# A change to a kernel

A Trainium2 kernel in Tile for eight cores. Each change is traced through the code before it is run; then its result is given, and at the end why.

## The inputs

From the reference program:

~~~python
D_MODEL = 2048
BATCH = 1
SEQ = 512
DEPTH = 1
GRID_W = 64
CTX_LEN = 256
N_MIXERS = 4
NORM_EPS = 1e-6
D_FF = 4 * D_MODEL
N_ADA = 6
FNO_GROUPS = 4
GMLP_CHUNK = 128
GMLP_HEADS = 16
GMLP_WIDTH = D_MODEL
DIFF_HEADS = 8
DIFF_HEAD_DIM = D_MODEL // DIFF_HEADS // 2
DIFF_BLOCK_Q = 128
ROPE_THETA = 10000.0
GLA_HEADS = 4
GLA_DK = D_MODEL // 2
GLA_DV = D_MODEL
GLA_DK_HEAD = GLA_DK // GLA_HEADS
GLA_DV_HEAD = GLA_DV // GLA_HEADS
GLA_GATE_RANK = 16
GLA_TAU = 16.0
GLA_CHUNK = 64
GLA_IN = 2 * GLA_DK + 2 * GLA_DV + 2 * GLA_GATE_RANK
kernel_name = 'hybrid_interleaved_fourier_gmlp_diffattn_gla_dit'
_drawn_inputs = setup_float32
def setup_float32(seed: int = 0) -> dict:
    key = jax.random.key(0)
    keys = iter(jax.random.split(key, 32))
    f32 = jnp.float32
    d = D_MODEL
    def nrm(shape, scale):
        return jax.random.normal(next(keys), shape, f32) * scale
    def gain(shape):
        return 1.0 + 0.05 * jax.random.normal(next(keys), shape, f32)
    n_a, n_b, n_c, n_d = (_layer_count(m) for m in range(N_MIXERS))
    return {
        'x': nrm((BATCH, SEQ, d), 1.0),
        'c': nrm((BATCH, d), 1.0),
        'ctx': nrm((BATCH, CTX_LEN, d), 1.0),
        'c_ctx': nrm((d,), 1.0),
        'w_ada': nrm((DEPTH, d, N_ADA * d), 0.5 * d ** -0.5),
        'b_ada': nrm((DEPTH, N_ADA * d), 0.02),
        'g_norm_mix': gain((DEPTH, d)),
        'g_norm_ffn': gain((DEPTH, d)),
        'w_ffn_in': nrm((DEPTH, d, D_FF), d ** -0.5),
        'w_ffn_out': nrm((DEPTH, D_FF, d), D_FF ** -0.5),
        'g_final': gain((d,)),
        'fno_w_out': nrm((n_a, d, d), d ** -0.5),
        'gmlp_w_in': nrm((n_b, d, 2 * GMLP_WIDTH), d ** -0.5),
        'gmlp_ln_g': gain((n_b, GMLP_WIDTH)),
        'gmlp_ln_b': nrm((n_b, GMLP_WIDTH), 0.02),
        'gmlp_w_s': nrm((n_b, GMLP_HEADS, GMLP_CHUNK, GMLP_CHUNK), GMLP_CHUNK ** -0.5),
        'gmlp_b_s': gain((n_b, GMLP_HEADS, GMLP_CHUNK)),
        'gmlp_w_out': nrm((n_b, GMLP_WIDTH, d), GMLP_WIDTH ** -0.5),
        'diff_w_in': nrm((n_c, d, 3 * d), d ** -0.5),
        'diff_lambda': nrm((n_c, 4, DIFF_HEAD_DIM), 0.1),
        'diff_subln_g': gain((n_c, 2 * DIFF_HEAD_DIM)),
        'diff_w_out': nrm((n_c, d, d), d ** -0.5),
        'gla_w_in': nrm((n_d, d, GLA_IN), d ** -0.5),
        'gla_w_gate_up': nrm((n_d, 2, GLA_GATE_RANK, GLA_DK), GLA_GATE_RANK ** -0.5),
        'gla_b_gate': nrm((n_d, 2, GLA_DK), 0.1),
        'gla_norm_g': gain((n_d, GLA_DV_HEAD)),
        'gla_w_out': nrm((n_d, GLA_DV, d), GLA_DV ** -0.5),
    }
def setup_float32(seed=0):
    import zlib
    import numpy as np
    out = dict(_drawn_inputs(seed))
    spreads = {}
    factors = {'g_norm_mix': 4.867, 'g_norm_ffn': 3.326}
    for name, (base, spread) in spreads.items():
        noise = np.random.default_rng([zlib.crc32(name.encode()), seed]).standard_normal(out[name].shape)
        drawn = base * np.exp(spread * noise) if base else spread * noise
        out[name] = jnp.asarray(drawn.astype(out[name].dtype))
    for name, factor in factors.items():
        out[name] = (out[name] * factor).astype(out[name].dtype)
    return out
def setup_inputs():
    return {k: jnp.asarray(v).astype(jnp.bfloat16) for k, v in setup_float32(0).items()}
~~~

## The kernel

This version passes the check below.

~~~python
import numpy as np
import ml_dtypes
import concourse.tile as tile
import concourse.bass as bass
from concourse import mybir
A8 = ("core_a", "core_b", "hbm")
BF = mybir.dt.bfloat16
F32 = mybir.dt.float32
ALU = mybir.AluOpType
ACTF = mybir.ActivationFunctionType
PSUM = bass.MemoryType.PSUM
N = 512
D = 2048
def input_shard_spec():
    return {
        "w_ffn_in": (None, None, A8),
        "w_ffn_out": (None, A8, None),
        "fno_w_out": (None, None, A8),
        "g_norm_mix": (None, A8),
        "g_norm_ffn": (None, A8),
        "g_final": (A8,),
    }
def _tables():
    s = 1.0 / np.sqrt(N)
    n = np.arange(N)[:, None].astype(np.float64)
    kc = np.arange(0, 257)[None, :]
    ks = np.arange(1, 256)[None, :]
    fn = np.concatenate([np.cos(2 * np.pi * ((n * kc) % N) / N), np.sin(2 * np.pi * ((n * ks) % N) / N)], axis=1) * s
    fn = fn.reshape(128, 4 * N)
    c = np.arange(1, 257)[None, :]
    w = np.where(c == 256, 0.5, 1.0)
    l = np.arange(1, 257)[:, None].astype(np.float64)
    wl = np.where(l == 256, 0.5, 1.0)
    gt = np.concatenate([np.cos(2 * np.pi * ((l * c) % N) / N) * w * wl, np.sin(2 * np.pi * ((l * c) % N) / N) * (c != 256) * (l != 256)], axis=1) * s
    gt = gt.reshape(2, 128, N).transpose(1, 0, 2).reshape(128, 2 * N)
    e = np.zeros((128, 2, 4, 8))
    for g in range(4):
        e[:, :, g, 2 * g] = s
    e[127, 1] *= 0.5
    ident = np.eye(128)
    q = np.arange(128) // 2
    rowmap = (q[:, None] // 4 == np.arange(16)[None, :]).astype(np.float32)
    tmask = (q[:, None] % 4 == np.arange(4)[None, :]).astype(np.float32)
    bf = ml_dtypes.bfloat16
    em = np.concatenate([e.reshape(128, 64), ident], axis=1).astype(bf)
    return fn.astype(bf), gt.astype(bf), em, np.concatenate([rowmap, tmask], axis=1)
def kernel(tc, ins, outs):
    nc = tc.nc
    V, S, T, GP, SP = nc.vector, nc.scalar, nc.tensor, nc.gpsimd, nc.sync
    groups = [list(range(8))]
    fn_np, gt_np, em_np, st_np = _tables()
    fn_d = nc.inline_tensor(fn_np, name="fn_tab")
    gt_d = nc.inline_tensor(gt_np, name="gt_tab")
    em_d = nc.inline_tensor(em_np, name="em_tab")
    st_d = nc.inline_tensor(st_np, name="st_tab")
    pid = SP.partition_id()
    h = pid % 2
    g512 = (pid // 2) * 512
    offA = g512 + 128 * h
    offB = g512 + ((1 + pid) % 2) * 128 + 256
    own = 256 * pid
    pidT = T.partition_id()
    hT = pidT % 2
    offT = (pidT // 2) * 512 + 128 * hT
    wada = ins["w_ada"][0].rearrange("(p j) (s c) -> p j s c", p=128, s=6)
    bada = ins["b_ada"][:, :].rearrange("o (s c) -> o s c", s=6)
    x2d = ins["x"][0]
    inst = {}
    from contextlib import ExitStack
    with ExitStack() as st_:
        sb = st_.enter_context(tc.tile_pool(name="sb", bufs=1))
        ps = st_.enter_context(tc.tile_pool(name="ps", bufs=1, space=PSUM))
        hst = ExitStack()
        hd = hst.enter_context(tc.tile_pool(name="hd", bufs=1))
        est = ExitStack()
        e1 = est.enter_context(tc.tile_pool(name="e1", bufs=1))
        def bank(i, shape, dt=F32, nm="acc"):
            return ps.tile(shape, dt, name=f"{nm}", tag=f"b{i}")
        wa1 = hd.tile([128, 16, 2, 256], BF, name="wa1")
        wga1 = hd.tile([128, 16, 256], BF, name="wga1")
        wsc2 = hd.tile([128, 16, 256], BF, name="wsc2")
        wf = hd.tile([128, 2, 2, 4, 256], BF, name="wf")
        w00 = hd.tile([1, 4, 256], BF, name="w00")
        fn = e1.tile([128, 4, N], BF, name="fn")
        gt = hd.tile([128, 2, N], BF, name="gt")
        xst = e1.tile([128, 1024], BF, name="xst")
        stt = e1.tile([128, 20], F32, name="stt")
        xA = e1.tile([128, 4, 129], BF, name="xA")
        xB = e1.tile([128, 4, 128], BF, name="xB")
        xo = sb.tile([128, 4, 256], BF, name="xo")
        gmix = hd.tile([1, 256], BF, name="gmix")
        gffn = hd.tile([1, 256], BF, name="gffn")
        c_sb = sb.tile([128, 16], BF, name="c_sb")
        em = sb.tile([128, 192], BF, name="em")
        brow = sb.tile([1, 6, 256], BF, name="brow")
        gfin = sb.tile([1, 256], BF, name="gfin")
        wsh2 = sb.tile([128, 16, 256], BF, name="wsh2")
        wga2 = sb.tile([128, 16, 256], BF, name="wga2")
        wi = sb.tile([128, 16, 1024], BF, name="wi")
        rsg = sb.tile([128, 4], F32, name="rsg")
        adaR = sb.tile([4, 8, 256], BF, name="adaR")
        ag1 = sb.tile([128, 8, N], BF, name="ag1")
        ag1e = sb.tile([8, 257], BF, name="ag1e")
        ssg = sb.tile([8, N], BF, name="ssg")
        h2g = [sb.tile([128, 8, N], BF, name=f"h2g{j}") for j in range(2)]
        shg = sb.tile([128, 8, 2], BF, name="shg")
        rr = [sb.tile([128, 8, 256], BF, name=f"rr{t}") for t in range(4)]
        yg = [sb.tile([128, 8, 129], F32, name=f"yg{t}") for t in range(4)]
        shared = [rsg, adaR, ag1, ag1e, ssg, h2g[0], h2g[1], shg] + rr + yg
        with tc.collective(replica_groups=groups, shared_outs=[t[:] for t in shared], sems=16) as cc, \
                tc.manual_schedule():
            semi = iter(cc.sems)
            def after(d, i):
                tc.add_manual_dep(d.ins, i.ins.name, mybir.DependencyInfo(mybir.DependencyClass.Sync, mybir.DependencyReason.DATA), reason="order of loads")
            def bcast(out, in_, **kw):
                sem = next(semi)
                inc = cc.remote_dma_broadcast_einops(out, in_, remote_sem=sem, **kw)
                cc.wait_inc(sem, inc, acquire=[out])
            bulk = []
            def load(out, in_, gate=None):
                d = SP.dma_start(out=out, in_=in_)
                total = 0
                for prev, size in reversed(bulk):
                    total += size
                    if total >= 3 << 18:
                        after(d, prev)
                        break
                if gate is not None:
                    after(d, gate)
                bulk.append((d, 2 * int(np.prod(out.shape))))
            xv = x2d.rearrange("(p t) c -> p t c", t=4)
            S.dma_start(out=xst[:], in_=x2d.rearrange("r (h c) -> (r h) c", h=2)[bass.ds(128 * S.partition_id(), 128), :])
            S.dma_start(out=c_sb[:], in_=ins["c"][0].rearrange("(p j) -> p j", p=128))
            S.dma_start(out=stt[:], in_=st_d[:, :])
            S.dma_start(out=gmix[:], in_=ins["g_norm_mix"][:, :])
            S.dma_start(out=em[:], in_=em_d[:, :])
            load(xA[:], xv[:, :, bass.ds(offA, 129)])
            load(xB[:], xv[:, :, bass.ds(offB, 128)])
            def load_a1(q):
                for s_i in range(2):
                    load(wa1[:, 4 * q:4 * q + 4, s_i], wada[:, 4 * q:4 * q + 4, s_i, bass.ds(own, 256)])
            load_a1(0)
            load(fn[:], fn_d[:, :].rearrange("p (t k) -> p t k", t=4))
            SP.dma_start(out=brow[:], in_=bada[:, :, bass.ds(own, 256)])
            for q in range(1, 4):
                load_a1(q)
            load(gt[:], gt_d[:, :].rearrange("p (t k) -> p t k", t=2))
            wfv = ins["fno_w_out"][0].rearrange("(g l) c -> l g c", g=4)
            load(wf[:, 1, 0], wfv[384:512])
            load(wf[:, 1, 1], wfv[256:384])
            load(wf[:, 0, 0], wfv[1:129])
            load(wf[:, 0, 1], wfv[129:257])
            SP.dma_start(out=w00[:], in_=wfv[0:1])
            for w_t, s_i in ((wga1, 2), (wsc2, 4)):
                for q in range(2):
                    load(w_t[:, 8 * q:8 * q + 8], wada[:, 8 * q:8 * q + 8, s_i, bass.ds(own, 256)])
                if s_i == 2:
                    load(xo[:], x2d.rearrange("(t p) c -> p t c", p=128)[:, :, bass.ds(own, 256)])
                    SP.dma_start(out=gffn[:], in_=ins["g_norm_ffn"][:, :])
                    SP.dma_start(out=gfin[:], in_=ins["g_final"][:].rearrange("(o c) -> o c", o=1))
            one = sb.tile([1, 1], BF, name="one")
            V.memset(one[:], 1.0)
            onesr = sb.tile([1, 128], BF, name="onesr")
            V.memset(onesr[:], 1.0)
            onesc = sb.tile([128, 1], BF, name="onesc")
            V.memset(onesc[:], 1.0)
            ones8 = sb.tile([8, 128], BF, name="ones8")
            V.memset(ones8[:], 1.0)
            epsc = sb.tile([128, 1], F32, name="epsc")
            V.memset(epsc[:], 1e-6)
            sc = sb.tile([128, 16], BF, name="sc")
            S.activation(sc[:], c_sb[:], ACTF.Silu)
            junk = e1.tile([128, 1024], BF, name="junk")
            ss0 = e1.tile([128, 1], F32, name="ss0")
            V.scalar_tensor_tensor(junk[:], xst[:], 1.0, xst[:], ALU.mult, ALU.mult, accum_out=ss0[:])
            ss4 = e1.tile([128, 4], F32, name="ss4")
            V.tensor_scalar(ss4[:], stt[:, 16:20], ss0[:], None, ALU.mult)
            pst = bank(4, [16, 4], nm="pst")
            T.matmul(pst[:], lhsT=stt[:, 0:16], rhs=ss4[:], start=True, stop=True)
            ssl = hd.tile([16, 4], F32, name="ssl")
            V.tensor_copy(ssl[:], pst[:])
            bcast(rsg[:], ssl[:], repeat="R p f -> S (R p) f")
            rs = hd.tile([128, 4], F32, name="rs")
            S.activation(rs[:], rsg[:], ACTF.Sqrt, scale=1.0 / D, bias=epsc[:])
            V.reciprocal(rs[:], rs[:])
            xAr = e1.tile([128, 4, 129], BF, name="xAr")
            xBr = e1.tile([128, 4, 128], BF, name="xBr")
            for t in range(4):
                V.tensor_scalar(xAr[:, t], xA[:, t], rs[:, t:t + 1], None, ALU.mult)
                S.activation(xBr[:, t], xB[:, t, ::-1], ACTF.Copy, scale=rs[:, t:t + 1])
            pu = bank(0, [128, N], nm="pu")
            pv = bank(1, [128, N], nm="pv")
            pe = bank(2, [1, 257], nm="pe")
            prow = bank(3, [1, N], nm="prow")
            for t in range(4):
                T.matmul(pu[:], lhsT=xAr[:, t, 1:129], rhs=fn[:, t], start=t == 0, stop=t == 3)
            for t in range(4):
                T.matmul(pv[:], lhsT=xBr[:, t], rhs=fn[:, t], start=t == 0, stop=t == 3)
            for t in range(4):
                T.matmul(pe[:], lhsT=xAr[:, t, 0:1], rhs=fn[:, t, 0:257], start=t == 0, stop=t == 3)
            for j in range(16):
                T.matmul(prow[:], lhsT=sc[:, j:j + 1], rhs=wa1[:, j].rearrange("p s c -> p (s c)"), start=j == 0, stop=False)
            T.matmul(prow[:], lhsT=one[:], rhs=brow[:, 0:2].rearrange("o s c -> o (s c)"), start=False, stop=True)
            arow = e1.tile([1, 4, 256], BF, name="arow")
            V.scalar_tensor_tensor(arow[:, 1], prow[:, 256:512], 1.0, gmix[:], ALU.add, ALU.mult)
            S.activation(arow[:, 0], prow[:, 0:256], ACTF.Copy)
            V.tensor_copy(arow[:, 3], arow[:, 1, ::-1])
            S.activation(arow[:, 2], prow[:, 255::-1], ACTF.Copy)
            bcast(adaR[:], arow[:], repeat="R p a f -> S (p a) R f")
            aR = adaR[:].rearrange("a r f -> a (r f)")
            pcol = bank(4, [128, 6], nm="pcol")
            T.matmul(pcol[:, 0:2], lhsT=aR[:, bass.ds(offT + 1, 128)], rhs=em[0:4, 64:66], start=True, stop=True)
            T.matmul(pcol[:, 2:4], lhsT=aR[:, bass.ds(offT + 256, 128)], rhs=em[0:4, 66:68], start=True, stop=True)
            T.matmul(pcol[0:1, 4:6], lhsT=aR[:, bass.ds(offT, 1)], rhs=em[0:4, 64:66], start=True, stop=True)
            mc = hd.tile([128, 4], F32, name="mc")
            m0 = hd.tile([1, 2], F32, name="m0")
            V.tensor_copy(mc[:], pcol[:, 0:4])
            V.tensor_copy(m0[:], pcol[0:1, 4:6])
            mcn = hd.tile([128, 2], F32, name="mcn")
            V.tensor_scalar(mcn[:, 0:1], mc[:, 3:4], -1.0, None, ALU.mult)
            V.tensor_tensor(mcn[:, 1:2], mc[:, 0:1], mc[:, 2:3], ALU.add)
            V.tensor_scalar(mcn[:, 1:2], mcn[:, 1:2], float(np.sqrt(N)), None, ALU.mult)
            V.tensor_scalar(m0[:, 0:1], m0[:, 0:1], float(np.sqrt(N)), None, ALU.mult)
            t1 = e1.tile([128, N], F32, name="t1")
            S.activation(t1[:], pu[:], ACTF.Copy, scale=mc[:, 1:2])
            V.tensor_tensor(t1[:, 0:1], t1[:, 0:1], mcn[:, 1:2], ALU.add)
            pay = hd.tile([128, N], BF, name="pay")
            paye = hd.tile([1, 257], BF, name="paye")
            V.scalar_tensor_tensor(pay[:, 0:257], pv[:, 0:257], mc[:, 3:4], t1[:, 0:257], ALU.mult, ALU.add)
            V.scalar_tensor_tensor(pay[:, 257:N], pv[:, 257:N], mcn[:, 0:1], t1[:, 257:N], ALU.mult, ALU.add)
            S.activation(paye[:], pe[:], ACTF.Copy, scale=m0[:, 1:2])
            S.activation(paye[:, 0:1], pe[:, 0:1], ACTF.Identity, scale=m0[:, 1:2], bias=m0[:, 0:1])
            bcast(ag1[:], pay[:], repeat="R p f -> S p R f")
            bcast(ag1e[:], paye[:], repeat="R p f -> S (R p) f")
            est.close()
            e2 = hst.enter_context(tc.tile_pool(name="e2", bufs=1, reuse_waits="tile"))
            flip = hd.tile([128, 128], BF, name="flip")
            V.tensor_copy(flip[:], em[:, 191:63:-1])
            w0r = hd.tile([1, 256], BF, name="w0r")
            V.memset(w0r[:], float(1 / np.sqrt(N)))
            V.memset(w0r[:, 255:256], float(0.5 / np.sqrt(N)))
            w0e = hd.tile([1, 4, 8], BF, name="w0e")
            V.memset(w0e[:], 0.0)
            for g in range(4):
                V.memset(w0e[:, g, 2 * g:2 * g + 1], float(1 / np.sqrt(N)))
            we = hd.tile([128, 2, 2, 4, 256], BF, name="we")
            wfl = hd.tile([128, 2, 4, 256], BF, name="wfl")
            for i in range(2):
                for gp in range(2):
                    pf = bank(5 + gp, [128, 2, 256], nm="pf")
                    T.matmul(pf[:].rearrange("p g c -> p (g c)"), lhsT=flip[:], rhs=wf[:, 1, i, 2 * gp:2 * gp + 2].rearrange("p g c -> p (g c)"), start=True, stop=True)
                    S.activation(wfl[:, i, 2 * gp:2 * gp + 2], pf[:], ACTF.Copy)
                V.tensor_tensor(we[:, 0, i], wf[:, 0, i], wfl[:, i], ALU.add)
                V.tensor_tensor(we[:, 1, i], wf[:, 0, i], wfl[:, i], ALU.subtract)
            gh = [hd.tile([128, N], BF, name=f"gh{r}") for r in range(8)]
            for r in range(8):
                g, hh = r // 2, r % 2
                pg = bank(5 + r % 2, [128, N], nm="pg")
                for s_i in range(2):
                    for i in range(2):
                        T.matmul(pg[:, 256 * s_i:256 * s_i + 256], lhsT=gt[:, i, 256 * s_i + 128 * hh:256 * s_i + 128 * hh + 128],
                                 rhs=we[:, s_i, i, g], start=i == 0, stop=i == 1 and s_i == 1)
                    if s_i == 0:
                        T.matmul(pg[:, 0:256], lhsT=w0r[:, 128 * hh:128 * hh + 128], rhs=w00[:, g], start=False, stop=True)
                if r % 2:
                    S.activation(gh[r][:], pg[:], ACTF.Copy)
                else:
                    V.tensor_copy(gh[r][:], pg[:])
            pg0 = bank(7, [8, 256], nm="pg0")
            for i in range(2):
                for g in range(4):
                    T.matmul(pg0[:], lhsT=em[:, 32 * i + 8 * g:32 * i + 8 * g + 8], rhs=we[:, 0, i, g], start=i == 0 and g == 0, stop=False)
            for g in range(4):
                T.matmul(pg0[:], lhsT=w0e[:, g], rhs=w00[:, g], start=False, stop=g == 3)
            g0 = hd.tile([8, 256], BF, name="g0")
            V.tensor_copy(g0[:], pg0[:])
            ident = em[:, 64:192]
            pxt = bank(4, [128, 2, N], BF, nm="pxt")
            for jt in range(2):
                for t in range(4):
                    T.transpose(pxt[:, jt, 128 * t:128 * t + 128], xo[:, t, 128 * jt:128 * jt + 128], ident)
            xT = e2.tile([128, 2, N], BF, name="xT")
            S.activation(xT[:], pxt[:], ACTF.Copy)
            pa = bank(2, [128, 8], nm="pa")
            for i, (w_t, s_i) in enumerate(((wga1, 2), (wsc2, 4))):
                for jt in range(2):
                    col = pa[:, 2 * i + jt:2 * i + jt + 1]
                    for j in range(16):
                        T.matmul(col, lhsT=w_t[:, j, 128 * jt:128 * jt + 128], rhs=sc[:, j:j + 1], start=j == 0, stop=False)
                    T.matmul(col, lhsT=brow[:, s_i, 128 * jt:128 * jt + 128], rhs=one[:], start=False, stop=True)
            for jt in range(2):
                T.matmul(pa[:, 6 + jt:7 + jt], lhsT=gffn[:, 128 * jt:128 * jt + 128], rhs=one[:], start=True, stop=True)
            ac = sb.tile([128, 8], F32, name="ac")
            V.tensor_copy(ac[:, 0:4], pa[:, 0:4])
            V.tensor_copy(ac[:, 6:8], pa[:, 6:8])
            m2 = sb.tile([128, 2], F32, name="m2")
            V.scalar_tensor_tensor(m2[:], ac[:, 2:4], 1.0, ac[:, 6:8], ALU.add, ALU.mult)
            xTm = e2.tile([128, 2, N], F32, name="xTm")
            for jt in range(2):
                S.activation(xTm[:, jt], xT[:, jt], ACTF.Copy, scale=m2[:, jt:jt + 1])
            dx = sb.tile([128, 2, N], BF, name="dx")
            x1T = e2.tile([128, 2, N], BF, name="x1T")
            sq = e2.tile([128, 2, N], BF, name="sq")
            h2m = e2.tile([128, 2, N], BF, name="h2m")
            pss = bank(7, [1, N], nm="pss")
            wiv = ins["w_ffn_in"][0].rearrange("(r j p) f -> p j r f", j=2, p=128)
            for jt in range(2):
                ppq = bank(jt, [128, N], nm="ppq")
                for r in range(8):
                    T.matmul(ppq[:, 257:N], lhsT=gh[r][:, 256 + 128 * jt:256 + 128 * jt + 128], rhs=ag1[:, r, 257:N], start=r == 0, stop=r == 7)
                for r in range(8):
                    T.matmul(ppq[:, 0:257], lhsT=gh[r][:, 128 * jt:128 * jt + 128], rhs=ag1[:, r, 0:257], start=r == 0, stop=False)
                T.matmul(ppq[:, 0:257], lhsT=g0[:, 128 * jt:128 * jt + 128], rhs=ag1e[:], start=False, stop=True)
                ga = ac[:, jt:jt + 1]
                qs = e2.tile([128, 255], F32, name=f"qs{jt}")
                S.activation(qs[:], ppq[:, 257:N], ACTF.Copy, scale=ga)
                S.activation(dx[:, jt, 0:257:256], ppq[:, 0:257:256], ACTF.Copy, scale=ga)
                V.scalar_tensor_tensor(dx[:, jt, 1:256], ppq[:, 1:256], ga, qs[:], ALU.mult, ALU.subtract)
                V.scalar_tensor_tensor(dx[:, jt, 511:256:-1], ppq[:, 1:256], ga, qs[:], ALU.mult, ALU.add)
                hm = V.scalar_tensor_tensor(h2m[:, jt], dx[:, jt], m2[:, jt:jt + 1], xTm[:, jt], ALU.mult, ALU.add)
                bcast(h2g[jt][:], h2m[:, jt], repeat="R p f -> S p R f")
                for fh in range(2):
                    for q in range(2):
                        load(wi[:, 8 * jt + 4 * q:8 * jt + 4 * q + 4, 512 * fh:512 * fh + 512], wiv[:, jt, 4 * q:4 * q + 4, 512 * fh:512 * fh + 512],
                             gate=None if (jt == 0 and fh == 0) else hm) if fh == 0 else None
            for jt in range(2):
                V.tensor_tensor(x1T[:, jt], dx[:, jt], xT[:, jt], ALU.add)
                S.activation(sq[:, jt], x1T[:, jt], ACTF.Square)
            for jt in range(2):
                T.matmul(pss[:], lhsT=onesc[:], rhs=sq[:, jt], start=jt == 0, stop=jt == 1)
            ssrow = hd.tile([1, N], BF, name="ssrow")
            V.tensor_copy(ssrow[:], pss[:])
            bcast(ssg[:], ssrow[:], repeat="R p f -> S (R p) f")
            for q in range(2):
                load(wsh2[:, 8 * q:8 * q + 8], wada[:, 8 * q:8 * q + 8, 3, bass.ds(own, 256)])
            for jt in range(2):
                for q in range(2):
                    load(wi[:, 8 * jt + 4 * q:8 * jt + 4 * q + 4, 512:1024], wiv[:, jt, 4 * q:4 * q + 4, 512:1024])
            for q in range(2):
                load(wga2[:, 8 * q:8 * q + 8], wada[:, 8 * q:8 * q + 8, 5, bass.ds(own, 256)])
            def wi_t(j, r):
                return wi[:, 8 * j + r]
            shacc = sb.tile([128, 256], F32, name="shacc")
            shb = sb.tile([128, 256], BF, name="shb")
            ga2b = sb.tile([128, 256], BF, name="ga2b")
            scf = sb.tile([128, 16], F32, name="scf")
            V.tensor_copy(scf[:], sc[:])
            def colsum(acc, out, w_t):
                for j in range(16):
                    o = out if j == 15 else acc
                    if j == 0:
                        V.tensor_scalar(o[:], w_t[:, j], scf[:, j:j + 1], None, ALU.mult)
                    else:
                        V.scalar_tensor_tensor(o[:], w_t[:, j], scf[:, j:j + 1], acc[:], ALU.mult, ALU.add)
            colsum(shacc, shb, wsh2)
            hst.close()
            tl = st_.enter_context(tc.tile_pool(name="tl", bufs=1, reuse_waits="tile"))
            wk = st_.enter_context(tc.tile_pool(name="wk", bufs=2, reuse_waits="tile"))
            wo = tl.tile([128, 8, D], BF, name="wo")
            wov = ins["w_ffn_out"][0].rearrange("(k p) d -> p k d", p=128)
            for k in range(8):
                load(wo[:, k], wov[:, k])
            aT = tl.tile([128, 8, N], BF, name="aT")
            bcol = sb.tile([128, 8], F32, name="bcol")
            rs2 = tl.tile([128, N], F32, name="rs2")
            def act_ff(f, z):
                tt = wk.tile([128, N], F32, name="tt")
                V.tensor_tensor(tt[:], z[:], rs2[:], ALU.mult)
                rl = wk.tile([128, N], F32, name="rl")
                S.activation(rl[:], tt[:], ACTF.Relu, bias=bcol[:, f:f + 1])
                V.tensor_tensor(aT[:, f], rl[:], rl[:], ALU.mult)
            zb = [bank(0, [128, N], nm="z"), bank(1, [128, N], nm="z"), bank(2, [128, N], nm="z"), bank(4, [128, N], nm="z")]
            for j in range(2):
                for f in range(4):
                    for r in range(8):
                        T.matmul(zb[f][:], lhsT=wi_t(j, r)[:, 128 * f:128 * f + 128], rhs=h2g[j][:, r], start=j == 0 and r == 0, stop=j == 1 and r == 7)
                    if j == 0 and f == 0:
                        prs = bank(5, [128, N], nm="prs")
                        T.matmul(prs[:], lhsT=ones8[:], rhs=ssg[:], start=True, stop=True)
                        S.activation(rs2[:], prs[:], ACTF.Sqrt, scale=1.0 / D, bias=epsc[:])
                        V.reciprocal(rs2[:], rs2[:])
                    if j == 0 and f == 3:
                        psh = bank(3, [128, 2], nm="psh")
                        for jt in range(2):
                            T.matmul(psh[:, jt:jt + 1], lhsT=shb[:, 128 * jt:128 * jt + 128], rhs=onesc[:], start=True, stop=False)
                            T.matmul(psh[:, jt:jt + 1], lhsT=brow[:, 3, 128 * jt:128 * jt + 128], rhs=one[:], start=False, stop=True)
                        shc = sb.tile([128, 2], BF, name="shc")
                        V.tensor_copy(shc[:], psh[:])
                        bcast(shg[:], shc[:], repeat="R p f -> S p R f")
            pb = bank(6, [128, 8], nm="pb")
            def bias(fs):
                for ff in fs:
                    for jj in range(2):
                        for r in range(8):
                            T.matmul(pb[:, ff:ff + 1], lhsT=wi_t(jj, r)[:, 128 * ff:128 * ff + 128], rhs=shg[:, r, jj:jj + 1],
                                     start=jj == 0 and r == 0, stop=jj == 1 and r == 7)
                V.tensor_copy(bcol[:, fs[0]:fs[-1] + 1], pb[:, fs[0]:fs[-1] + 1])
            for f in range(4, 8):
                z = bank((7, 3, 5, 6)[f - 4], [128, N], nm="z") if f < 7 else bank(0, [128, N], nm="z")
                for j in range(2):
                    for r in range(8):
                        T.matmul(z[:], lhsT=wi_t(j, r)[:, 128 * f:128 * f + 128], rhs=h2g[j][:, r], start=j == 0 and r == 0, stop=j == 1 and r == 7)
                if f == 4:
                    bias(range(0, 4))
                    for ff in range(4):
                        act_ff(ff, zb[ff])
                    bias(range(4, 8))
                    colsum(shacc, ga2b, wga2)
                act_ff(f, z)
            onesq = tl.tile([128, 128], BF, name="onesq")
            V.memset(onesq[:], 1.0)
            gr = tl.tile([128, 2, 256], F32, name="gr")
            x1k = tl.tile([128, 4, 256], F32, name="x1k")
            def late_small():
                pgr = bank(7, [128, 2, 256], nm="pgr")
                T.matmul(pgr[:, 0], lhsT=onesq[:], rhs=ga2b[:], start=True, stop=False)
                T.matmul(pgr[:, 0], lhsT=onesr[:], rhs=brow[:, 5], start=False, stop=True)
                T.matmul(pgr[:, 1], lhsT=onesr[:], rhs=gfin[:], start=True, stop=True)
                S.activation(gr[:], pgr[:], ACTF.Copy)
                for t in range(4):
                    px = bank(6 + t % 2, [128, 256], BF, nm="px")
                    for jt in range(2):
                        T.transpose(px[:, 128 * jt:128 * jt + 128], dx[:, jt, 128 * t:128 * t + 128], ident)
                    V.tensor_tensor(x1k[:, t], px[:], xo[:, t], ALU.add)
            def ffn_out(t, mid=None):
                sd = wk.tile([128, D], BF, name="sd")
                pos = [bank((4 * t + n) % 6, [128, N], nm="po") for n in range(4)]
                def mm(n, k):
                    T.matmul(pos[n][:], lhsT=aT[:, k, 128 * t:128 * t + 128], rhs=wo[:, k, N * n:N * n + N], start=k == 0, stop=k == 7)
                if t == 0:
                    for k in range(6):
                        for n in range(4):
                            mm(n, k)
                for n in range(4):
                    for k in range(6 if t == 0 else 0, 8):
                        mm(n, k)
                    if n % 2:
                        S.activation(sd[:, N * n:N * n + N], pos[n][:], ACTF.Copy)
                    else:
                        V.tensor_copy(sd[:, N * n:N * n + N], pos[n][:])
                    if n == 1 and mid is not None:
                        mid()
                bcast(rr[t][:], sd[:].rearrange("p (s f) -> p s f", s=8), rearrange="R p S f -> S p R f")
            def finish(t):
                xx = wk.tile([128, 256], F32, name="xx")
                if t == 3:
                    pr = bank(6, [128, 256], nm="pr")
                    for r in range(8):
                        T.matmul(pr[:], lhsT=ident, rhs=rr[t][:, r], start=r == 0, stop=r == 7)
                    V.tensor_tensor(xx[:], pr[:], gr[:, 0], ALU.mult)
                else:
                    s4 = wk.tile([128, 4, 256], F32, name="s4")
                    V.tensor_tensor(s4[:], rr[t][:, 0:4], rr[t][:, 4:8], ALU.add)
                    V.tensor_tensor(s4[:, 0:2], s4[:, 0:2], s4[:, 2:4], ALU.add)
                    V.tensor_tensor(s4[:, 0], s4[:, 0], s4[:, 1], ALU.add)
                    V.tensor_tensor(xx[:], s4[:, 0], gr[:, 0], ALU.mult)
                V.tensor_tensor(xx[:], xx[:], x1k[:, t], ALU.add)
                y = wk.tile([128, 129], F32, name="y")
                jk = wk.tile([128, 256], BF, name="jk")
                S.activation(jk[:], xx[:], ACTF.Square, accum_out=y[:, 128:129])
                V.tensor_tensor(y[:, 0:128].bitcast(BF), xx[:], gr[:, 1], ALU.mult)
                bcast(yg[t][:], y[:], repeat="R p f -> S p R f")
            def store(t):
                st = wk.tile([128, 2], F32, name="st")
                V.tensor_reduce(st[:, 0:1], yg[t][:, :, 128:129], mybir.AxisListType.XY, ALU.add)
                S.activation(st[:, 1:2], st[:, 0:1], ACTF.Sqrt, scale=1.0 / D, bias=epsc[:])
                V.reciprocal(st[:, 0:1], st[:, 1:2])
                ot = wk.tile([128, 8, 256], BF, name="ot")
                V.tensor_scalar(ot[:, 0:4], yg[t][:, 0:4, 0:128].bitcast(BF), st[:, 0:1], None, ALU.mult)
                S.activation(ot[:, 4:8], yg[t][:, 4:8, 0:128].bitcast(BF), ACTF.Copy, scale=st[:, 0:1])
                SP.dma_start(out=outs[0][0, 128 * t:128 * t + 128, :], in_=ot[:].rearrange("p r f -> p (r f)"))
            ffn_out(0, late_small)
            ffn_out(1, lambda: finish(0))
            def mid2():
                store(0)
                finish(1)
            def mid3():
                store(1)
                finish(2)
            ffn_out(2, mid2)
            ffn_out(3, mid3)
            store(2)
            finish(3)
            store(3)
~~~

## The check

Each version is built for the chip and then run in the instruction-level simulator with its race detector on. The run must end, and the outputs must be finite and agree with the reference within bounds. A version can fail by a data race, a semaphore race, a deadlock, NaN or inf, wrong values, a read of memory that it has not written, or a refusal by the build. The simulator fills memory that was never written with NaN and refuses most reads of bytes that still belong to an earlier tile. Tile gives a tile its slot at its first write; tiles of one tag take their slots in the order in which the code first writes them, while other ready work may be reordered; a deadlock over slots is found when the kernel is built. The race detector takes semaphore waits and drains, with what follows from them, as order. Queue order serves between TensorE's matmuls and transposes, except in the row-tile case below; on another engine it does not order a compute instruction's write after an earlier compute instruction's read, whatever the distance. It also counts as data races, when nothing orders them, two engines on one PSUM bank and 32-partition quadrant, reads included; two matmuls from different row tiles of one tiling mode into one bank and quadrant; and two Pool instructions in which different Q7 cores both read or both write the same 16 partitions, the cores being counted from each operand's start partition. A wait on an engine's compute instruction covers its earlier compute instructions. Most reads of SBUF or PSUM bytes last written under another tensor's name are refused, padding included.

## Change 1, to the kernel above

~~~diff
--- before.py
+++ after.py
@@ -122,35 +122,34 @@
                 total = 0
                 for prev, size in reversed(bulk):
                     total += size
-                    if total >= 3 << 18:
+                    if total >= 1 << 20:
                         after(d, prev)
                         break
                 if gate is not None:
                     after(d, gate)
                 bulk.append((d, 2 * int(np.prod(out.shape))))
             xv = x2d.rearrange("(p t) c -> p t c", t=4)
-            S.dma_start(out=xst[:], in_=x2d.rearrange("r (h c) -> (r h) c", h=2)[bass.ds(128 * S.partition_id(), 128), :])
             S.dma_start(out=c_sb[:], in_=ins["c"][0].rearrange("(p j) -> p j", p=128))
             S.dma_start(out=stt[:], in_=st_d[:, :])
             S.dma_start(out=gmix[:], in_=ins["g_norm_mix"][:, :])
-            S.dma_start(out=em[:], in_=em_d[:, :])
+            SP.dma_start(out=em[:], in_=em_d[:, :])
+            wfv = ins["fno_w_out"][0].rearrange("(g l) c -> l g c", g=4)
+            load(wf[:, 1, 0], wfv[384:512])
+            S.dma_start(out=xst[:], in_=x2d.rearrange("r (h c) -> (r h) c", h=2)[bass.ds(128 * S.partition_id(), 128), :])
+            load(wf[:, 0, 0], wfv[1:129])
+            load(wf[:, 1, 1], wfv[256:384])
+            load(wf[:, 0, 1], wfv[129:257])
+            SP.dma_start(out=w00[:], in_=wfv[0:1])
+            load(gt[:], gt_d[:, :].rearrange("p (t k) -> p t k", t=2))
+            load(fn[:], fn_d[:, :].rearrange("p (t k) -> p t k", t=4))
             load(xA[:], xv[:, :, bass.ds(offA, 129)])
             load(xB[:], xv[:, :, bass.ds(offB, 128)])
             def load_a1(q):
                 for s_i in range(2):
                     load(wa1[:, 4 * q:4 * q + 4, s_i], wada[:, 4 * q:4 * q + 4, s_i, bass.ds(own, 256)])
-            load_a1(0)
-            load(fn[:], fn_d[:, :].rearrange("p (t k) -> p t k", t=4))
+            for q in range(4):
+                load_a1(q)
             SP.dma_start(out=brow[:], in_=bada[:, :, bass.ds(own, 256)])
-            for q in range(1, 4):
-                load_a1(q)
-            load(gt[:], gt_d[:, :].rearrange("p (t k) -> p t k", t=2))
-            wfv = ins["fno_w_out"][0].rearrange("(g l) c -> l g c", g=4)
-            load(wf[:, 1, 0], wfv[384:512])
-            load(wf[:, 1, 1], wfv[256:384])
-            load(wf[:, 0, 0], wfv[1:129])
-            load(wf[:, 0, 1], wfv[129:257])
-            SP.dma_start(out=w00[:], in_=wfv[0:1])
             for w_t, s_i in ((wga1, 2), (wsc2, 4)):
                 for q in range(2):
                     load(w_t[:, 8 * q:8 * q + 8], wada[:, 8 * q:8 * q + 8, s_i, bass.ds(own, 256)])
@@ -170,16 +169,59 @@
             V.memset(epsc[:], 1e-6)
             sc = sb.tile([128, 16], BF, name="sc")
             S.activation(sc[:], c_sb[:], ACTF.Silu)
+            warm = sb.tile([1, 1], F32, name="warm")
+            S.activation(warm[:], epsc[0:1], ACTF.Sqrt)
             junk = e1.tile([128, 1024], BF, name="junk")
             ss0 = e1.tile([128, 1], F32, name="ss0")
             V.scalar_tensor_tensor(junk[:], xst[:], 1.0, xst[:], ALU.mult, ALU.mult, accum_out=ss0[:])
             ss4 = e1.tile([128, 4], F32, name="ss4")
             V.tensor_scalar(ss4[:], stt[:, 16:20], ss0[:], None, ALU.mult)
-            pst = bank(4, [16, 4], nm="pst")
+            pst = bank(7, [16, 4], nm="pst")
             T.matmul(pst[:], lhsT=stt[:, 0:16], rhs=ss4[:], start=True, stop=True)
             ssl = hd.tile([16, 4], F32, name="ssl")
             V.tensor_copy(ssl[:], pst[:])
             bcast(rsg[:], ssl[:], repeat="R p f -> S (R p) f")
+            flip = hd.tile([128, 128], BF, name="flip")
+            V.tensor_copy(flip[:], em[:, 191:63:-1])
+            w0r = hd.tile([1, 256], BF, name="w0r")
+            V.memset(w0r[:], float(1 / np.sqrt(N)))
+            V.memset(w0r[:, 255:256], float(0.5 / np.sqrt(N)))
+            w0e = hd.tile([1, 4, 8], BF, name="w0e")
+            V.memset(w0e[:], 0.0)
+            for g in range(4):
+                V.memset(w0e[:, g, 2 * g:2 * g + 1], float(1 / np.sqrt(N)))
+            we = hd.tile([128, 2, 2, 4, 256], BF, name="we")
+            wfl = hd.tile([128, 2, 4, 256], BF, name="wfl")
+            for i in range(2):
+                for gp in range(2):
+                    pf = bank(5 + gp, [128, 2, 256], nm="pf")
+                    T.matmul(pf[:].rearrange("p g c -> p (g c)"), lhsT=flip[:], rhs=wf[:, 1, i, 2 * gp:2 * gp + 2].rearrange("p g c -> p (g c)"), start=True, stop=True)
+                    S.activation(wfl[:, i, 2 * gp:2 * gp + 2], pf[:], ACTF.Copy)
+                V.tensor_tensor(we[:, 0, i], wf[:, 0, i], wfl[:, i], ALU.add)
+                V.tensor_tensor(we[:, 1, i], wf[:, 0, i], wfl[:, i], ALU.subtract)
+            gh = [hd.tile([128, N], BF, name=f"gh{r}") for r in range(8)]
+            for r in range(8):
+                g, hh = r // 2, r % 2
+                pg = bank(5 + r % 2, [128, N], nm="pg")
+                for s_i in range(2):
+                    for i in range(2):
+                        T.matmul(pg[:, 256 * s_i:256 * s_i + 256], lhsT=gt[:, i, 256 * s_i + 128 * hh:256 * s_i + 128 * hh + 128],
+                                 rhs=we[:, s_i, i, g], start=i == 0, stop=i == 1 and s_i == 1)
+                    if s_i == 0:
+                        T.matmul(pg[:, 0:256], lhsT=w0r[:, 128 * hh:128 * hh + 128], rhs=w00[:, g], start=False, stop=True)
+                if r % 2:
+                    S.activation(gh[r][:], pg[:], ACTF.Copy)
+                else:
+                    V.tensor_copy(gh[r][:], pg[:])
+            pg0 = bank(4, [8, 256], nm="pg0")
+            for i in range(2):
+                for g in range(4):
+                    T.matmul(pg0[:], lhsT=em[:, 32 * i + 8 * g:32 * i + 8 * g + 8], rhs=we[:, 0, i, g], start=i == 0 and g == 0, stop=False)
+            for g in range(4):
+                T.matmul(pg0[:], lhsT=w0e[:, g], rhs=w00[:, g], start=False, stop=g == 3)
+            g0 = hd.tile([8, 256], BF, name="g0")
+            V.tensor_copy(g0[:], pg0[:])
+            ident = em[:, 64:192]
             rs = hd.tile([128, 4], F32, name="rs")
             S.activation(rs[:], rsg[:], ACTF.Sqrt, scale=1.0 / D, bias=epsc[:])
             V.reciprocal(rs[:], rs[:])
@@ -234,47 +276,6 @@
             bcast(ag1e[:], paye[:], repeat="R p f -> S (R p) f")
             est.close()
             e2 = hst.enter_context(tc.tile_pool(name="e2", bufs=1, reuse_waits="tile"))
-            flip = hd.tile([128, 128], BF, name="flip")
-            V.tensor_copy(flip[:], em[:, 191:63:-1])
-            w0r = hd.tile([1, 256], BF, name="w0r")
-            V.memset(w0r[:], float(1 / np.sqrt(N)))
-            V.memset(w0r[:, 255:256], float(0.5 / np.sqrt(N)))
-            w0e = hd.tile([1, 4, 8], BF, name="w0e")
-            V.memset(w0e[:], 0.0)
-            for g in range(4):
-                V.memset(w0e[:, g, 2 * g:2 * g + 1], float(1 / np.sqrt(N)))
-            we = hd.tile([128, 2, 2, 4, 256], BF, name="we")
-            wfl = hd.tile([128, 2, 4, 256], BF, name="wfl")
-            for i in range(2):
-                for gp in range(2):
-                    pf = bank(5 + gp, [128, 2, 256], nm="pf")
-                    T.matmul(pf[:].rearrange("p g c -> p (g c)"), lhsT=flip[:], rhs=wf[:, 1, i, 2 * gp:2 * gp + 2].rearrange("p g c -> p (g c)"), start=True, stop=True)
-                    S.activation(wfl[:, i, 2 * gp:2 * gp + 2], pf[:], ACTF.Copy)
-                V.tensor_tensor(we[:, 0, i], wf[:, 0, i], wfl[:, i], ALU.add)
-                V.tensor_tensor(we[:, 1, i], wf[:, 0, i], wfl[:, i], ALU.subtract)
-            gh = [hd.tile([128, N], BF, name=f"gh{r}") for r in range(8)]
-            for r in range(8):
-                g, hh = r // 2, r % 2
-                pg = bank(5 + r % 2, [128, N], nm="pg")
-                for s_i in range(2):
-                    for i in range(2):
-                        T.matmul(pg[:, 256 * s_i:256 * s_i + 256], lhsT=gt[:, i, 256 * s_i + 128 * hh:256 * s_i + 128 * hh + 128],
-                                 rhs=we[:, s_i, i, g], start=i == 0, stop=i == 1 and s_i == 1)
-                    if s_i == 0:
-                        T.matmul(pg[:, 0:256], lhsT=w0r[:, 128 * hh:128 * hh + 128], rhs=w00[:, g], start=False, stop=True)
-                if r % 2:
-                    S.activation(gh[r][:], pg[:], ACTF.Copy)
-                else:
-                    V.tensor_copy(gh[r][:], pg[:])
-            pg0 = bank(7, [8, 256], nm="pg0")
-            for i in range(2):
-                for g in range(4):
-                    T.matmul(pg0[:], lhsT=em[:, 32 * i + 8 * g:32 * i + 8 * g + 8], rhs=we[:, 0, i, g], start=i == 0 and g == 0, stop=False)
-            for g in range(4):
-                T.matmul(pg0[:], lhsT=w0e[:, g], rhs=w00[:, g], start=False, stop=g == 3)
-            g0 = hd.tile([8, 256], BF, name="g0")
-            V.tensor_copy(g0[:], pg0[:])
-            ident = em[:, 64:192]
             pxt = bank(4, [128, 2, N], BF, nm="pxt")
             for jt in range(2):
                 for t in range(4):
@@ -326,11 +327,6 @@
             for jt in range(2):
                 V.tensor_tensor(x1T[:, jt], dx[:, jt], xT[:, jt], ALU.add)
                 S.activation(sq[:, jt], x1T[:, jt], ACTF.Square)
-            for jt in range(2):
-                T.matmul(pss[:], lhsT=onesc[:], rhs=sq[:, jt], start=jt == 0, stop=jt == 1)
-            ssrow = hd.tile([1, N], BF, name="ssrow")
-            V.tensor_copy(ssrow[:], pss[:])
-            bcast(ssg[:], ssrow[:], repeat="R p f -> S (R p) f")
             for q in range(2):
                 load(wsh2[:, 8 * q:8 * q + 8], wada[:, 8 * q:8 * q + 8, 3, bass.ds(own, 256)])
             for jt in range(2):
@@ -349,10 +345,13 @@
                 for j in range(16):
                     o = out if j == 15 else acc
                     if j == 0:
-                        V.tensor_scalar(o[:], w_t[:, j], scf[:, j:j + 1], None, ALU.mult)
+                        GP.tensor_scalar(o[:], w_t[:, j], scf[:, j:j + 1], None, ALU.mult)
                     else:
-                        V.scalar_tensor_tensor(o[:], w_t[:, j], scf[:, j:j + 1], acc[:], ALU.mult, ALU.add)
-            colsum(shacc, shb, wsh2)
+                        GP.scalar_tensor_tensor(o[:], w_t[:, j], scf[:, j:j + 1], acc[:], ALU.mult, ALU.add)
+            pdm = bank(3, [128, N], nm="pdm")
+            for i in range(14):
+                T.matmul(pdm[:], lhsT=gh[7][:, 0:128], rhs=ag1[:, 7], start=True, stop=True)
+            ssrow = sb.tile([1, N], BF, name="ssrow")
             hst.close()
             tl = st_.enter_context(tc.tile_pool(name="tl", bufs=1, reuse_waits="tile"))
             wk = st_.enter_context(tc.tile_pool(name="wk", bufs=2, reuse_waits="tile"))
@@ -363,23 +362,31 @@
             aT = tl.tile([128, 8, N], BF, name="aT")
             bcol = sb.tile([128, 8], F32, name="bcol")
             rs2 = tl.tile([128, N], F32, name="rs2")
-            def act_ff(f, z):
+            rls = {}
+            def act_a(f, z):
                 tt = wk.tile([128, N], F32, name="tt")
                 V.tensor_tensor(tt[:], z[:], rs2[:], ALU.mult)
-                rl = wk.tile([128, N], F32, name="rl")
-                S.activation(rl[:], tt[:], ACTF.Relu, bias=bcol[:, f:f + 1])
-                V.tensor_tensor(aT[:, f], rl[:], rl[:], ALU.mult)
+                rls[f] = wk.tile([128, N], F32, name="rl")
+                S.activation(rls[f][:], tt[:], ACTF.Relu, bias=bcol[:, f:f + 1])
+            def act_b(f):
+                V.tensor_tensor(aT[:, f], rls[f][:], rls[f][:], ALU.mult)
             zb = [bank(0, [128, N], nm="z"), bank(1, [128, N], nm="z"), bank(2, [128, N], nm="z"), bank(4, [128, N], nm="z")]
             for j in range(2):
                 for f in range(4):
                     for r in range(8):
                         T.matmul(zb[f][:], lhsT=wi_t(j, r)[:, 128 * f:128 * f + 128], rhs=h2g[j][:, r], start=j == 0 and r == 0, stop=j == 1 and r == 7)
                     if j == 0 and f == 0:
+                        for jt in range(2):
+                            T.matmul(pss[:], lhsT=onesc[:], rhs=sq[:, jt], start=jt == 0, stop=jt == 1)
+                        V.tensor_copy(ssrow[:], pss[:])
+                        bcast(ssg[:], ssrow[:], repeat="R p f -> S (R p) f")
+                        colsum(shacc, shb, wsh2)
+                    if j == 0 and f == 2:
                         prs = bank(5, [128, N], nm="prs")
                         T.matmul(prs[:], lhsT=ones8[:], rhs=ssg[:], start=True, stop=True)
                         S.activation(rs2[:], prs[:], ACTF.Sqrt, scale=1.0 / D, bias=epsc[:])
                         V.reciprocal(rs2[:], rs2[:])
-                    if j == 0 and f == 3:
+                    if j == 1 and f == 3:
                         psh = bank(3, [128, 2], nm="psh")
                         for jt in range(2):
                             T.matmul(psh[:, jt:jt + 1], lhsT=shb[:, 128 * jt:128 * jt + 128], rhs=onesc[:], start=True, stop=False)
@@ -387,6 +394,7 @@
                         shc = sb.tile([128, 2], BF, name="shc")
                         V.tensor_copy(shc[:], psh[:])
                         bcast(shg[:], shc[:], repeat="R p f -> S p R f")
+                        colsum(shacc, ga2b, wga2)
             pb = bank(6, [128, 8], nm="pb")
             def bias(fs):
                 for ff in fs:
@@ -402,11 +410,14 @@
                         T.matmul(z[:], lhsT=wi_t(j, r)[:, 128 * f:128 * f + 128], rhs=h2g[j][:, r], start=j == 0 and r == 0, stop=j == 1 and r == 7)
                 if f == 4:
                     bias(range(0, 4))
-                    for ff in range(4):
-                        act_ff(ff, zb[ff])
+                    act_a(0, zb[0])
+                    for ff in range(1, 4):
+                        act_a(ff, zb[ff])
+                        act_b(ff - 1)
                     bias(range(4, 8))
-                    colsum(shacc, ga2b, wga2)
-                act_ff(f, z)
+                act_a(f, z)
+                act_b(f - 1)
+            act_b(7)
             onesq = tl.tile([128, 128], BF, name="onesq")
             V.memset(onesq[:], 1.0)
             gr = tl.tile([128, 2, 256], F32, name="gr")
@@ -422,7 +433,7 @@
                     for jt in range(2):
                         T.transpose(px[:, 128 * jt:128 * jt + 128], dx[:, jt, 128 * t:128 * t + 128], ident)
                     V.tensor_tensor(x1k[:, t], px[:], xo[:, t], ALU.add)
-            def ffn_out(t, mid=None):
+            def ffn_out(t, mid):
                 sd = wk.tile([128, D], BF, name="sd")
                 pos = [bank((4 * t + n) % 6, [128, N], nm="po") for n in range(4)]
                 def mm(n, k):
@@ -438,8 +449,8 @@
                         S.activation(sd[:, N * n:N * n + N], pos[n][:], ACTF.Copy)
                     else:
                         V.tensor_copy(sd[:, N * n:N * n + N], pos[n][:])
-                    if n == 1 and mid is not None:
-                        mid()
+                    if n in mid:
+                        mid[n]()
                 bcast(rr[t][:], sd[:].rearrange("p (s f) -> p s f", s=8), rearrange="R p S f -> S p R f")
             def finish(t):
                 xx = wk.tile([128, 256], F32, name="xx")
@@ -466,19 +477,13 @@
                 S.activation(st[:, 1:2], st[:, 0:1], ACTF.Sqrt, scale=1.0 / D, bias=epsc[:])
                 V.reciprocal(st[:, 0:1], st[:, 1:2])
                 ot = wk.tile([128, 8, 256], BF, name="ot")
-                V.tensor_scalar(ot[:, 0:4], yg[t][:, 0:4, 0:128].bitcast(BF), st[:, 0:1], None, ALU.mult)
-                S.activation(ot[:, 4:8], yg[t][:, 4:8, 0:128].bitcast(BF), ACTF.Copy, scale=st[:, 0:1])
+                V.tensor_scalar(ot[:, 0:6], yg[t][:, 0:6, 0:128].bitcast(BF), st[:, 0:1], None, ALU.mult)
+                S.activation(ot[:, 6:8], yg[t][:, 6:8, 0:128].bitcast(BF), ACTF.Copy, scale=st[:, 0:1])
                 SP.dma_start(out=outs[0][0, 128 * t:128 * t + 128, :], in_=ot[:].rearrange("p r f -> p (r f)"))
-            ffn_out(0, late_small)
-            ffn_out(1, lambda: finish(0))
-            def mid2():
-                store(0)
-                finish(1)
-            def mid3():
-                store(1)
-                finish(2)
-            ffn_out(2, mid2)
-            ffn_out(3, mid3)
+            ffn_out(0, {1: late_small})
+            ffn_out(1, {1: lambda: finish(0)})
+            ffn_out(2, {0: lambda: store(0), 1: lambda: finish(1)})
+            ffn_out(3, {0: lambda: store(1), 1: lambda: finish(2)})
+            finish(3)
             store(2)
-            finish(3)
             store(3)
~~~

### Trace

1. Hunks in order.
- The `load` window goes from `3 << 18` to `1 << 20` bytes.
- Loads are reordered: `em` moves to SP; `wf`, `w00`, `gt` and `fn` come earlier; `brow` comes after `wa1`; `xst` is issued later on ACT.
- `warm` is added. `pst` moves from bank 4 to bank 7. The weight fold (`flip` … `g0`, `ident`) moves ahead of `rs`, and `pg0` moves from bank 7 to bank 4.
- The `pss`/`ssrow`/`ssg` block leaves its place before `hst.close()` and goes into the first FFN loop. `ssrow` becomes an `sb` tile.
- `colsum` moves to GP, and both of its calls move.
- 14 `pdm` matmuls use bank 3.
- `act_ff` splits into `act_a`/`act_b`, with `rl` kept in `rls`.
- `prs` moves to f == 2 and `psh` to j == 1, f == 3.
- `mid` becomes a dict, `store` splits 6/2, and the tail runs `finish(3)`, `store(2)`, `store(3)`.

2. Loads. `after(d, prev)` only points backward in `bulk`, so the wider window makes no cycle. `em`, `wf`, `w00` and `gt` are still each loaded once under their own names and before any traced reader. `xst` spans 128 rows as before. `brow` is first read in `prow`, after its load. No reader has lost its writer.

3. `warm`: `S.activation(warm[:], epsc[0:1], ACTF.Sqrt)` reads `epsc`, set by `V.memset` just above. Shape is [1,1] on both sides, and nobody reads `warm`.

4. PSUM order by bank, by first write.
- Bank 4: `pg0`, `pcol`, `pxt`, `zb[3]`, later `po`. `pg0` is last read by `V.tensor_copy(g0[:], pg0[:])`, which is written before `pcol`.
- Bank 7: `pst`, `pss`, `z` for f = 4, `pgr`, later `px`. `pss` is made by the old line `pss = bank(7, ...)` but is now first written at j == 0, f == 0, still ahead of f = 4. `pst` is read by `ssl` long before.
- Bank 3: `prow`, `pdm`, `psh`, `z` for f = 5, later `po`. `pdm` has no reader. All 14 writes are TensorE, and `psh` follows on the same engine.
- Banks 5 and 6: `pf`, `pg`, then `prs` and `pb` as before.

No tag order is inverted.

5. The moved fold. Does any step wait on something later? `flip` needs `em`; `pf` needs `flip` and `wf`; `pg` needs `gt`, `we`, `w0r` and `w00`. None needs `rsg`, so ACT and VectorE reach `rs` afterwards. Within `pg` the second half opens with `start=True` on columns 256:512 only after the first half has closed at `w00`, so the cleared bits harm no open sum; that is the bank-wide clear described by the Trainium skill, PSUM page.

6. Space. The `hd` tiles lie beside `e1`, and the totals are near the limit.
- `sb`: 2048+32+384+3072+512+8192+8192+32768+32+4096+8192+544+1024+16384+32+16384+16512 = 118400. Small constants with `warm` add 672, `ac` and `m2` 64, `dx` 2048, `ssrow` 1024, `shacc` 1024, `shb` and `ga2b` 1024, and `scf`, `shc`, `bcol` 128. Total 124384.
- `hd`: 46080 loaded, 160 small, 1568 `pay` and `paye`, 832 `flip`, `w0r`, `w0e`, 12288 `we` and `wfl`, 8192 `gh`, 512 `g0`: 69632.
- `e1`: 16608, so 210624 in all.
- Tail: `tl` 49408 plus `wk` 2 × 18496 = 86400, so 210784 in all.

The usable space is about 208 KiB, so both fit with about 2 KiB left.

7. `sq` after the close. `sq = e2.tile(...)`, and `e2` belongs to `hst`. `hst.close()` now stands before `T.matmul(pss[:], lhsT=onesc[:], rhs=sq[:, jt], ...)`. `ssrow` was moved to `sb`, but `sq` was not. Can a later tile take these bytes first?
- `e2` begins at 69632 past `sb`. `sq` sits at 77824 in tile() order, or at 81920 in first-write order.
- `tl` ends at 49408, so `wo`, whose loads are written before the `pss` matmul, does not reach it.
- `wk` by tag: `tt` 49408, `rl` 53504, `sd` 57600, `xx` 65792, `s4` 67840, `y` 76032, `jk` 77120, `st` 78144, `ot` 78208 to 86400.

So the later owner is `ot` in most of these bytes; in tile() order `jk` and `st` touch the start.

8. Are those writes ordered after the read? `jk` is written in `finish(0)`, which needs `rr[0]`, hence `aT`, hence `rs2`, `ssg`, `ssrow`, `pss`, and so the completed `sq` matmul. `ot` comes later still. If the pools stack as computed, neither stale bytes nor a race follow. Whether the builder accepts an access after its pool's close, or places the release ahead of that reader and so finds a cycle, is not settled by printed lines. This stays the open risk.

9. `colsum` on GP. Operands `wsh2`, `wga2`, `scf`, `shacc`, `shb`, `ga2b` are all SBUF, so the ban on GpSimd in PSUM does not bite. All start at partition 0, so core k keeps its own 16 partitions in every instruction, and the cross-core hazard in the Trainium skill's GPSIMD page does not arise. The accumulator chain is tracked by tile. `scf` is written by VectorE before `hst.close()`. `shacc` is reused by the second call, which begins with a fresh product, so the sums are right.

10. `psh` needs `shb` from GP, which needs `wsh2`; that load precedes `wo` on SP. `ga2b` is first read in `late_small`, after its call. `ssg` is sent before `prs` reads it at f == 2. Broadcasts still number 16: `rsg`, `adaR`, `ag1`, `ag1e`, two `h2g`, `ssg`, `shg`, four `rr`, four `yg`, matching `sems=16`.

11. `rl` with two slots: `act_a(0)`, `act_a(1)`, `act_b(0)`, then `act_a(2)` takes the slot just freed. In the middle, `act_a(4)` is written with only `rl` 3 still live, then `act_b(3)`. At the end come `act_a(7)`, `act_b(6)`, `act_b(7)`. At most two are live, and all eight `aT` columns are written. `z` for f = 7 in bank 0 follows the read by `act_a(0, zb[0])`.

12. Tail. `mid[0]` in `ffn_out(2)` is `store(0)`, after `finish(0)`'s broadcast. `finish(3)` before `store(2)` uses bank 6, free of `px`. The halves 0:6 and 6:8 cover `ot`.

13. Arithmetic, banks, counts and space all close. The riskiest access is `rhs=sq[:, jt]` after `hst.close()`. What covers its bytes is the dependence of `jk` and `ot` on `rs2`, through `V.tensor_tensor(tt[:], z[:], rs2[:], ALU.mult)`. A pass is forecast, narrowly. If it fails, the likeliest way is a build-time deadlock or refusal over that late read.

Verdict before the run: it passes the check (chance of passing: 55 in 100).

### Result

The version was refused by the build.

~~~text
ValueError: I-622: Engine Pool is invalid for TensorScalarPtr instruction. Must be DVE. A scalar_tensor_tensor runs only on the Vector engine (DVE), and the compiler refuses the program. Use nc.vector.scalar_tensor_tensor
~~~

## Trying a fix

The message says that a `scalar_tensor_tensor`, built as a TensorScalarPtr instruction, runs only on DVE and was given the engine Pool. The only such line on `GP` is in `colsum`: `GP.scalar_tensor_tensor(o[:], w_t[:, j], scf[:, j:j + 1], acc[:], ALU.mult, ALU.add)`. Each call takes that branch for j = 1 to 15, so `colsum(shacc, shb, wsh2)` and `colsum(shacc, ga2b, wga2)` together build thirty refused instructions. Change 1 set this off by replacing `V` with `GP` there. Step 9 checked memory and partitions but not whether the engine has the operation. The repair here puts the fused multiply-add on VectorE. A Pool product and a Pool add would need another tile, and space is near the limit. `GP.tensor_scalar` is a different call, built first at j = 0 and not named, so it stays; every other `scalar_tensor_tensor` is already on `V`.

~~~diff
--- before.py
+++ after.py
@@ -348,5 +348,5 @@
                         GP.tensor_scalar(o[:], w_t[:, j], scf[:, j:j + 1], None, ALU.mult)
                     else:
-                        GP.scalar_tensor_tensor(o[:], w_t[:, j], scf[:, j:j + 1], acc[:], ALU.mult, ALU.add)
+                        V.scalar_tensor_tensor(o[:], w_t[:, j], scf[:, j:j + 1], acc[:], ALU.mult, ALU.add)
             pdm = bank(3, [128, N], nm="pdm")
             for i in range(14):
~~~

All fused multiply-adds are then on VectorE, with the same operands and sums and no new bytes. `shacc` now passes from Pool to VectorE after j = 0 and back for the second call; both are tracked tile accesses. VectorE waits there only for the `wsh2` and `wga2` loads, which need nothing later, so no cycle arises. What may still show is the read of `sq` after `hst.close()`, or a Pool refusal of the remaining `tensor_scalar`. A pass is more likely than not. Chance of passing: 66 in 100.

The patched version passed the check.

The run confirms that the build accepts the one-line patch, the remaining `GP.tensor_scalar` and the late read of `sq`; the patched version was not run on a chip. The patch cures the fault for the check. It gives up most of the move of `colsum` to Pool: 30 of its 32 instructions are on VectorE again. At j = 1 VectorE also waits for the Pool product in `shacc`, not for the loads alone; that product needs nothing later either. The rest of the change stands, and no other line needs mending.

## Why change 1 failed

Which operations an engine can execute is a rule of its own, apart from where the operands lie, what their shapes are and in what order the instructions run. The rule comes from the build's own message: this fused multiply-add is accepted on the Vector engine alone. Before the change the prefix `V` in `colsum` kept the lines within it.

On a chip. The build refuses this version, so no program exists and nothing reaches a chip.

The trace in hindsight. Step 9 went wrong. It named the move of `colsum` to GP, then tested only operand memory ("are all SBUF"), start partitions and the chain of sums, and did not ask whether Pool executes each instruction.

The printed diff shows `V.scalar_tensor_tensor` becoming `GP.scalar_tensor_tensor`, and every other `scalar_tensor_tensor` in the kernel is issued on `V`. The Trainium skill's GPSIMD page, under common operations, names `memset` and `tensor_copy`. Whether Pool also executes this fused form was a question to keep open.

Step 13, which says that arithmetic, banks, counts and space close, inherits the gap; its fallback named a build refusal, but over `sq`. That late read of `sq` after `hst.close()`, left open in step 8, stands unchanged in the patched version, which passed, so neither an objection by the builder nor a cycle arises there. The space totals of step 6 recount correctly.

To carry over. When a change swaps the engine prefix on an instruction, check that the target engine executes that very instruction before checking its operands.
